# A change to a kernel

A Trainium2 kernel in raw Bass. Each change is traced through the code before it is run; then its result is given, and at the end why.

## The inputs

From the reference program:

~~~python
D_MODEL = 1024
BATCH = 1
SEQ = 512
DEPTH = 2
LRU_WIDTH = D_MODEL
LRU_BLOCKS = 8
LRU_BLOCK = LRU_WIDTH // LRU_BLOCKS
CONV_WIDTH = 4
LRU_C = 8.0
FOX_HEADS = 16
FOX_HEAD_DIM = D_MODEL // FOX_HEADS
FOX_WIDTH = FOX_HEADS * FOX_HEAD_DIM
FOX_BLOCK = 128
MLSTM_HEADS = 8
MLSTM_HEAD_DIM = D_MODEL // MLSTM_HEADS
MLSTM_WIDTH = MLSTM_HEADS * MLSTM_HEAD_DIM
MLSTM_CHUNK = 64
N_BRANCHES = 3
PEER_HEADS = 8
PEER_TOPK = 16
N_KEYS = 128
N_EXPERTS = N_KEYS * N_KEYS
PEER_QDIM = 256
PEER_HALF = PEER_QDIM // 2
PEER_BLOCK = 64
NORM_EPS = 1e-6
IN_SIZES = (LRU_WIDTH, 3 * FOX_WIDTH, FOX_HEADS, 3 * MLSTM_WIDTH, 2 * MLSTM_HEADS, MLSTM_WIDTH, N_BRANCHES * D_MODEL)
IN_COLS = LRU_WIDTH + 3 * FOX_WIDTH + FOX_HEADS + 3 * MLSTM_WIDTH + 2 * MLSTM_HEADS + MLSTM_WIDTH + N_BRANCHES * D_MODEL
kernel_name = 'hybrid_rglru_fox_mlstm_peer'
~~~

The reference program's inputs, by name, type and shape:

~~~text
x: float32 [1, 512, 1024]
norm1_w: float32 [2, 1024]
w_in: float32 [2, 1024, 11296]
lru_conv_w: float32 [2, 4, 1024]
lru_conv_b: float32 [2, 1024]
lru_wa: float32 [2, 8, 128, 128]
lru_ba: float32 [2, 1024]
lru_wx: float32 [2, 8, 128, 128]
lru_bx: float32 [2, 1024]
lru_lambda: float32 [2, 1024]
fox_fgate_b: float32 [2, 16]
mlstm_igate_b: float32 [2, 8]
mlstm_fgate_b: float32 [2, 8]
mlstm_norm_w: float32 [2, 1024]
merge_gate_b: float32 [2, 3072]
w_br_lru: float32 [2, 1024, 1024]
w_br_fox: float32 [2, 1024, 1024]
w_br_mlstm: float32 [2, 1024, 1024]
w_out: float32 [2, 1024, 1024]
norm2_w: float32 [2, 1024]
peer_wq: float32 [2, 1024, 2048]
peer_subkeys1: float32 [2, 128, 128]
peer_subkeys2: float32 [2, 128, 128]
peer_u: float32 [2, 16384, 1024]
peer_v: float32 [2, 16384, 1024]
final_norm_w: float32 [1024]
~~~

## The kernel

This version passes the check below. Parts that the changes do not touch are left out, as marked.

~~~python
from contextlib import ExitStack
from itertools import chain
import concourse.bass as bass
from concourse import mybir
import numpy as np
F32 = mybir.dt.float32
F32R = mybir.dt.float32r
I32 = mybir.dt.int32
U32 = mybir.dt.uint32
ALU = mybir.AluOpType
ACT = mybir.ActivationFunctionType
AX = mybir.AxisListType
ds = bass.ds
P = 128
SEQ = 512
D = 1024
DEPTH = 2
TT = SEQ // P
KC = D // P
EPS = 1e-6
FOX_H, FOX_D = 16, 64
ML_H, ML_D = 8, 128
CONV = 4
TOPK = 16
N_KEYS = 128
# ... lines 26 to 28 left out
C_LRU, C_FOX, C_FOXF = 0, D, D + 3 * D
C_ML = C_FOXF + FOX_H
C_MLI = C_ML + 3 * D
C_MLF = C_MLI + ML_H
C_O = C_MLF + ML_H
C_GATE = C_O + D
NROW = ML_H + FOX_H
I_ROW = 32
GATES = I_ROW + ML_H
DENSE = 3
# ... lines 39 to 45 stand in the diff
NG = 6
ROUNDS = dict(LRU=2, FV=2, MA=4, FQ=4, MV=2, MB=4, MO=2, MQ=4, MC=4, OUT=2, WQ=4, UE=NCHUNK // 4, VE=NCHUNK // 4)
NROUND = sum(ROUNDS.values())
ROUND0 = {p: sum(list(ROUNDS.values())[:n]) for n, p in enumerate(ROUNDS)}
NSTREAM = 4 * ROUND0["UE"]
LOADS = {p: n for p, n in ROUNDS.items() if p not in ("WQ", "UE")}
NLOAD = sum(LOADS.values())
LOAD0 = {p: sum(list(LOADS.values())[:n]) for n, p in enumerate(LOADS)}
DRAINS = {p: n for p, n in ROUNDS.items() if p != "VE"} | dict(ACC=1)
NDRAIN = sum(DRAINS.values())
# ... lines 56 to 62 stand in the diff
_at = 0
for _n, _w in (("conv_w", CONV * KC), ("conv_b", KC), ("ba", KC), ("bx", KC), ("gate_b", 3 * KC),
               ("lam", KC), ("nw", KC), ("fbias", 1), ("ibias", 1), ("sub", 2 * P), ("wgate", KC * GATES)):
# ... lines 66 to 69 left out
class Count:
    def __init__(self, sem, plan, credit=0):
        self.sem, self.plan, self.credit, self.start = sem, plan, credit, {}
        n = 0
        for phase, (iters, per) in plan.items():
            self.start[phase] = n
            n += iters * per
        self.total = n
    def at(self, L, phase, i, n):
        return L * self.total + i * self.plan[phase][1] + (self.start[phase] + n + self.credit)
class Chain:
    def __init__(self, eng, count, L, phase, i):
        self.eng, self.count, self.where, self.n = eng, count, (L, phase, i), 0
    def step(self, ins):
        ins.then_inc(self.count.sem, 1)
# ... lines 85 to 104 left out
def build(nc, x_in, w_stream, w_lru, pvec, nrows, fnorm, u_tab, v_tab, out):
    g_spill = nc.dram_tensor("g_spill", (NCHUNK // 4, P, 4 * ND), F32).ap()
    w_spill = nc.dram_tensor("w_spill", (NB, P, NCHUNK * WB), F32).ap()
    with ExitStack() as ctx:
        def sb(name, shape, dt=F32):
            return ctx.enter_context(nc.sbuf_tensor(name, shape, dt))
        def sem(name):
            return ctx.enter_context(nc.semaphore(name))
        bank = [ctx.enter_context(nc.psum_tensor(f"bank{b}", [P, SEQ], F32)) for b in range(2)]
# ... lines 114 to 116 left out
        vg_at = -(-nc.sbuf_base // 32) * 32
        vg = sb("vg", [P, 2 * KC, SEQ])
        hn_at = nc.sbuf_base
        hn = sb("hn", [P, TT, D])
        big_at = nc.sbuf_base
        big = sb("big", [P, 2 * KC, SEQ])
        att_at = nc.sbuf_base
# ... lines 124 to 129 stand in the diff
        y_lo = nc.alloc_sbuf_tensor_at("y_lo", [P, KC, SEQ], F32R, offset=big_at)
        m_hi = nc.alloc_sbuf_tensor_at("m_hi", [P, KC, SEQ], F32R, offset=vg_at)
        m_lo = nc.alloc_sbuf_tensor_at("m_lo", [P, KC, SEQ], F32R, offset=big_at + 4 * KC * SEQ)
        xT = sb("xT", [P, KC, SEQ], F32R)
        w_hi = [sb(f"w_hi{b}", [P, D], F32R) for b in range(2)]
        w_lo = [sb(f"w_lo{b}", [P, D], F32R) for b in range(2)]
        ring = [sb(f"ring{s}", [P, D]) for s in range(4)]
        pv = sb("pv", [P, PV_KEPT])
        nwb = sb("nwb", [P, D])
# ... lines 139 to 143 left out
        qk = sb("qk", [P, 4, SEQ])
# ... lines 145 to 151 left out
        iota_f = sb("iota_f", [P, TOPK])
# ... lines 153 to 158 left out
        iota_k = sb("iota_k", [P, N_KEYS])
# ... lines 160 to 172 left out
        vst = sb("vst", [P, TT, 2, P])
# ... lines 174 to 180 left out
        R = merged[:, 4:8, :]
        TI = og[:, 0:4, :]
        A = og[:, 4:8, :]
# ... lines 184 to 199 left out
        kval = bflat[:, 2048:2304].rearrange("p (g n) -> p g n", g=16)
        vals = bflat[:, 2304:3328].rearrange("p (t a n) -> p t a n", t=TT, n=TOPK)
        idxf = bflat[:, 3328:4352].rearrange("p (t a n) -> p t a n", t=TT, n=TOPK)
# ... lines 203 to 208 stand in the diff
        eqb = att[:, 1024:2048]
        tv = att[:, 2048:2176].rearrange("p (h n) -> p h n", h=PEER_H)
        posa = att[:, 2176:2304]
# ... lines 212 to 214 left out
        wts_s = att[:, 2816:2944]
# ... lines 216 to 219 left out
        posu = att[:, 3336:3464].bitcast(U32)
        posu2 = att[:, 3464:3720].bitcast(U32).rearrange("p (a n) -> p a n", a=2)
        vflat = vg[:, :, :].rearrange("p a n -> p (a n)")
# ... lines 223 to 232 stand in the diff
        cf = [att[:, n * ND:(n + 1) * ND] for n in range(2)]
        ch = [nc.alloc_sbuf_tensor_at(f"ch{n}", [P, ND], F32R, offset=att_at + 4 * (1024 + n * ND)) for n in range(2)]
        cl = [nc.alloc_sbuf_tensor_at(f"cl{n}", [P, ND], F32R, offset=big_at + 4 * (4 * ND + n * ND)) for n in range(2)]
        def pcol(name, a, b=None):
            c0 = PV_COLS[name][0]
            return pv[:, c0 + a:c0 + (a + 1 if b is None else b)]
# ... lines 239 to 250 left out
        proj_done = sem("proj_done")
        g_ready = [sem(f"g_ready{q}") for q in range(NG)]
        g_stored = [sem(f"g_stored{s}") for s in range(4)]
        g_loaded = [sem(f"g_loaded{z}") for z in range(2)]
# ... lines 255 to 261 stand in the diff
        pad_ready = sem("pad_ready")
        ms_final = sem("ms_final")
        sd_final = sem("sd_final")
# ... lines 265 to 267 left out
        work = [dict(N1=(1, 2), G=(1, int(b == 0)), LRU=(2, 2), COLS=(1, int(b >= 2)),
                     FQ=(4, (8, 8, 16, 22)[b]), MQ=(4, (4, 4, 6, 6)[b]), N2=(1, 2), WQ=(4, 1),
                     UT=(DENSE, int(b == 2)), UW=(WROUNDS, 2 * int(b < 2)), ACC=(1, 1))
                for b in range(4)]
        drained += [Count(drained_sem[4 + b], {p: n for p, n in work[b].items() if p != "UT"}, 1) for b in range(4)]
        filled = {4 + b: Count(sem(f"filled{4 + b}"), {p: n for p, n in work[b].items() if p != "ACC"}) for b in range(4)}
        one = lambda *names: {n: (1, 1) for n in names}
        layer_done = Count(sem("layer_done"), one("L"), 1)
        ms_ready = Count(sem("ms_ready"), one("N1", "N2"))
        sd_ready = Count(sem("sd_ready"), one("N1", "N2"))
        xh_ready = Count(sem("xh_ready"), dict(N1=(1, KC), N2=(1, KC)))
        split = dict(G=(1, 1), **{p: (n, 4) for p, n in ROUNDS.items() if p != "VE"})
        vsplit = dict(VE=(ROUNDS["VE"], 4))
        hi_done = Count(sem("hi_done"), split)
        split_ready = Count(sem("split_ready"), split)
        turned = Count(sem("turned"), dict(UE=(ROUNDS["UE"], 4)))
        vhi_done = Count(sem("vhi_done"), vsplit)
# ... lines 285 to 291 stand in the diff
        conv_done = Count(sem("conv_done"), dict(LRU=(2, 4)))
        la_ready = Count(sem("la_ready"), dict(LRU=(2, 1)))
        ea_ready = Count(sem("ea_ready"), dict(LRU=(2, 2)))
# ... lines 295 to 313 left out
        best_done = Count(sem("best_done"), dict(WQ=(4, 1)), 1)
        wsm_in = Count(sem("wsm_in"), dict(T=(TT, 1)))
# ... lines 316 to 321 stand in the diff
        cf_ready = Count(sem("cf_ready"), vsplit)
        ch_ready = Count(sem("ch_ready"), vsplit)
        cl_ready = Count(sem("cl_ready"), vsplit)
        dve_step = Count(sem("dve_step"), dict(
            N1=(1, 1), P=(1, 17), G=(1, 23), LRU=(2, 21), FQ=(4, 16), MQ=(4, 6),
            N2=(1, 5), WQ=(3, 82)))
        last_key_step = Count(sem("last_key_step"), dict(REST=(1, 88)))
        square_done = Count(sem("square_done"), dict(T=(TT, 1)), TT)
        choose_step = Count(sem("choose_step"), dict(T=(DENSE, 64)))
        sparse_step = Count(sem("sparse_step"), dict(S=(1, 68)))
        dve_total = dve_step.total
        def stand(eng):
            eng.sem_inc(waits_taken, 1)
# ... lines 335 to 340 left out
        def slots_done(L, phase, i, n):
            return 4 * rnd(L, phase, i) + (n + 4)
        block = ctx.enter_context(nc.Block())
        @block.sync
        def _(sp):
            sp.dma_start(x[:, :, :], x_in.rearrange("(t p) d -> p t d", p=P)).then_inc(x_loaded, 16)
            def load_round(L, r, src):
                for s in range(4):
                    sp.wait_ge(proj_done, 4 * (L * NROUND + r) + (s + 1))
                    sp.dma_start(ring[s][:, :], src(s)).then_inc(w_ready[s], 16)
            def query_round(L, i):
                for s in range(4):
                    sp.wait_ge(proj_done, slots_done(L, "WQ", i, s - 3))
                    src = w_stream[L * NSTREAM + (4 * i + (4 * ROUND0["WQ"] + s))].rearrange("(k b) n -> b k n", b=32)
                    for q in range(4):
                        sp.dma_start(ring[s][32 * q:32 * q + 32, :].rearrange("b (k n) -> b k n", k=4),
                                     src[:, :, 256 * q:256 * q + 256]).then_inc(wq_ready[s], 16)
# ... lines 358 to 368 stand in the diff
            def load_value(L, i, s):
                sp.dma_start(ring[s][:, :], v_tab[ds(L * N_KEYS * N_KEYS + 4 * P * i + s * P, P), :])\
                    .then_inc(w_ready[s], 16)
            def store_gelu(L, i, s):
                sp.wait_ge(drained_sem[s], drnd(L, "UE", i) + 2)
                sp.dma_start(g_spill[ds(i, 1), :, s * ND:(s + 1) * ND].rearrange("o p n -> (o p) n"), gst[s])\
                    .then_inc(g_stored[s], 16)
            def load_gelu(L, i, z):
                sp.dma_start(gin[z], g_spill[ds(i, 1), :, :].rearrange("o p (s n) -> (o p) s n", s=4))\
                    .then_inc(g_loaded[z], 16)
            def load_weights(i, q):
                sp.dma_start(win[q].rearrange("p b i t -> p b (i t)"),
                             w_spill[:, :, ds(4 * WB * i, 4 * WB)].rearrange("b p n -> p b n")).then_inc(w_loaded[q], 16)
            with sp.Fori(0, DEPTH) as L:
                with sp.Fori(0, ROUND0["WQ"]) as r:
                    load_round(L, r, lambda s: w_stream[L * NSTREAM + (4 * r + s)])
                with sp.Fori(0, ROUNDS["WQ"]) as i:
                    query_round(L, i)
# ... lines 387 to 395 stand in the diff
                    for z in range(2):
                        expert_round(L, 4 * b + (LEAD + 1 + 2 * z))
                        expert_round(L, 4 * b + (LEAD + 2 + 2 * z))
                        for w in range(2):
                            sp.wait_ge(drained_sem[4 + w], drained[4 + w].at(L, "UW", 4 * b, 4 * z + 4))
                            stand(sp)
                        sp.dma_start(w_spill[ds(2 * b + z, 1), :, :].rearrange("o p n -> (o p) n"), wst_at[z])\
                            .then_inc(w_stored[z], 16)
                for i in range(LEAD + 1 + WROUNDS, ROUNDS["UE"]):
                    expert_round(L, i)
                for z in range(2):
                    sp.wait_ge(w_stored[z], 16 * (NB // 2) * (L + 1) + 16)
                load_weights(0, 0)
                for s in range(4):
                    sp.wait_ge(g_stored[s], 16 * ROUNDS["UE"] * (L + 1))
                load_gelu(L, 0, 0)
                load_gelu(L, 1, 1)
# ... lines 413 to 419 stand in the diff
                    load_value(L, 0, s)
                for s in range(4):
                    store_gelu(L, ROUNDS["UE"] - 1, s)
                for s in range(4):
                    sp.wait_ge(proj_done, slots_done(L, "VE", 1, s - 3))
                    load_value(L, 1, s)
                for s in range(4):
                    sp.wait_ge(g_stored[s], 16 * ROUNDS["UE"] * (L + 1) + 16)
                stand(sp)
                def value_round(i, y, weights=True):
                    sp.wait_ge(cf_ready.sem, cf_ready.at(L, "VE", i, -4))
# ... lines 431 to 433 left out
                    for s in range(4):
                        sp.wait_ge(proj_done, slots_done(L, "VE", i, s - 3))
# ... lines 436 to 441 left out
            sp.wait_ge(layer_done.sem, DEPTH + 1)
            sp.dma_start(nwb[:, :], fnorm.partition_broadcast(P)).then_inc(fnw_loaded, 16)
            for t in range(TT):
                sp.wait_ge(out_ready, t + 1)
                sp.dma_start(out[t * P:(t + 1) * P, :], hn[:, t, :]).then_inc(out_done, 16)
            sp.wait_ge(out_done, 16 * TT)
        @block.gpsimd
        def _(pool):
# ... lines 450 to 454 left out
            nc.gpsimd.iota(iota_i[:, :], pattern=[[1, TOPK]], base=0, channel_multiplier=0).then_inc(pool_step, 1)
            nc.gpsimd.iota(iota_ki[:, :], pattern=[[1, N_KEYS]], base=0, channel_multiplier=0).then_inc(pool_step, 1)
# ... lines 457 to 463 left out
            nc.gpsimd.tensor_copy(iota_f[:, :], iota_i[:, :]).then_inc(consts_ready, 1)
            nc.gpsimd.tensor_copy(iota_k[:, :], iota_ki[:, :]).then_inc(consts_ready, 1)
# ... lines 466 to 470 left out
            def gather(L, table, n):
                if n >= NG:
                    pool.wait_ge(g_used.sem, g_used.at(L, "U", 0, n - NG + 1))
                stand(pool)
                nc.gpsimd.indirect_dma_start(
                    out=grow[n % NG], out_offset=None, in_=table,
                    in_offset=bass.IndirectOffsetOnAxis(ap=eidx[:, n % SLOTS:n % SLOTS + 1], axis=0))\
                    .then_inc(g_ready[n % NG], 16)
            def expert_low(L, r, s):
                pool.wait_ge(hi_done.sem, hi_done.at(L, "UE", r, s + 1))
# ... lines 481 to 493 left out
            def split_round(L, ph, i, slots=range(4)):
                for s in slots:
                    if ph == "WQ":
                        pool.wait_ge(wq_ready[s], 64 * (ROUNDS["WQ"] * L + i) + 64)
                    else:
                        pool.wait_ge(w_ready[s], loaded(L, ph, i))
                    pool.wait_ge(proj_done, slots_done(L, ph, i, s - 1))
# ... lines 501 to 504 left out
            with pool.Fori(0, DEPTH) as L:
# ... lines 506 to 512 left out
                with pool.Fori(0, 4) as i:
# ... lines 514 to 516 left out
                    nc.gpsimd.tensor_copy(sel[0:NROW, :, :], ident[0:NROW, ds(4 * i + ML_H, 4)]
                                          .unsqueeze(2).to_broadcast([NROW, 4, P])).then_inc(sel_ready.sem, 1)
# ... lines 519 to 522 left out
                with pool.Fori(0, 4) as i:
# ... lines 524 to 526 left out
                    stand(pool)
                    nc.gpsimd.tensor_copy(sel[:, 0:2, :], head_hot[:, ds(2 * i, 2)]
                                          .unsqueeze(2).to_broadcast([M_AT + ML_H, 2, P])).then_inc(sel_ready.sem, 1)
                    for s in range(4):
                        pool.wait_ge(drained[s].sem, drained[s].at(L, "MV", 1, 1))
                    stand(pool)
                    nc.gpsimd.tensor_copy(vst[:, :, :, :].rearrange("p t a n -> p t (a n)"),
                                          v_sb[:, :, ds(2 * P * i, 2 * P)]).then_inc(vst_ready.sem, 1)
                    split_round(L, "MQ", i, (2, 3))
                split_rounds(L, "MC")
                split_rounds(L, "OUT")
                split_rounds(L, "WQ")
                with pool.Fori(0, LEAD + 4) as r:
                    for c in range(4):
                        expert_low(L, r, c)
                pool.wait_ge(eidx_ready.sem, eidx_ready.at(L, "T", 0, 2))
                for n in range(NG):
                    gather(L, u_tab, n)
                n, used = NG, 0
                for c in range(4 * (LEAD + 4), 2 * NCHUNK):
                    if c < NCHUNK:
                        expert_low(L, c // 4, c % 4)
                    elif c % 2 == 0:
                        value_low(L, c // 4 - ROUNDS["UE"], c % 4)
                    for _ in range(used):
                        if n < 2 * SLOTS:
                            gather(L, u_tab if n < SLOTS else v_tab, n)
                            n += 1
                    used = ROWS[c]
                assert n == 2 * SLOTS
        @block.tensor
        def _(pe):
# ... lines 559 to 563 left out
            def transpose_norm(L, ph):
                for c in range(KC):
                    b = 4 + c % 4
                    fill_wait(b, L, ph, 0, c // 4)
                    for t in range(TT):
                        if c == 0:
                            pe.wait_ge(hn_ready.sem, hn_ready.at(L, ph, 0, t + 1))
# ... lines 571 to 589 left out
            def project(L, ph, i, s, x, low_wait=lambda: None):
                pe.wait_ge(split_ready.sem, split_ready.at(L, ph, i, s + 1))
                pe.wait_ge(drained_sem[s], drnd(L, ph, i) + 1)
                high_low(bank[s][:, :], lambda c: [w[s % 2][:, c * P:(c + 1) * P] for w in (w_hi, w_lo)], x, low_wait)\
                    .then_inc(proj_done, 1)
            def project_tokens(L, ph, i, hi, lo):
                for s in range(4):
# ... lines 597 to 608 left out
                    mm.then_inc(proj_done, 1)
# ... lines 610 to 620 left out
            with pe.Fori(0, DEPTH) as L:
# ... lines 622 to 624 left out
                high_low(bank[4][0:GATES, :], lambda c: [w[0][:, c * GATES:(c + 1) * GATES] for w in (w_hi, w_lo)],
                         x_parts(xl_mix), lambda: low_wait(L, "N1")).then_inc(filled[4].sem, 1)
# ... lines 627 to 782 left out
                    pe.wait_ge(hi_done.sem, hi_done.at(L, "UE", i, s + 1))
                    pe.wait_ge(drained_sem[(s + 2) % 4], drnd(L, "UE", i) + 1 + s // 2)
# ... lines 785 to 789 left out
                    pe.wait_ge(split_ready.sem, split_ready.at(L, "UE", i, s + 1))
# ... lines 791 to 795 left out
                    pe.wait_ge(drained_sem[s], drnd(L, "UE", 0) + 1)
# ... lines 797 to 801 left out
                    pe.wait_ge(chosen.sem, chosen.at(L, "T", d, 1))
# ... lines 803 to 805 left out
                        pe.wait_ge(hot_ready.sem, hot_ready.at(L, "UW", 8 * d, 0))
# ... lines 807 to 814 left out
                            pe.wait_ge(hot_ready.sem, hot_ready.at(L, "UW", k + 8 * d, s + 1))
# ... lines 816 to 849 left out
                last = ROUNDS["VE"] - 1
# ... lines 851 to 859 left out
        def _(act):
# ... lines 861 to 890 left out
            with act.Fori(0, DEPTH) as L:
                act.wait_ge(layer_done.sem, layer_done.at(L, "L", 0, 0))
# ... lines 893 to 898 left out
                act.wait_ge(hn_ready.sem, hn_ready.at(L, "N1", 0, TT))
# ... lines 900 to 902 left out
                    tile = lp[:, 0, :] if ph == "P" else rows[:, 1, :]
# ... lines 904 to 938 left out
                with act.Fori(0, 4) as i:
                    for s in range(4):
                        proj_wait(L, "FQ", i, s)
                        nc.scalar.activation(qk[:, s, :], bank[s][:, :], ACT.Copy,
                                             scale=FOX_D ** -0.5 if s % 2 == 0 else 1.0)\
# ... lines 944 to 946 left out
                    for kind, u in fox_steps():
# ... lines 948 to 965 left out
                        if kind == "Y":
                            act.wait_ge(filled[7].sem, filled[7].at(L, "FQ", i, n7 + 1))
                            nc.scalar.copy(yT[:, 2 * i + u, :], bank[7][:, :]).then_inc(drained_sem[7], 1)
# ... lines 969 to 988 left out
                with act.Fori(0, 4) as i:
# ... lines 990 to 992 left out
                    for s in range(4):
                        proj_wait(L, "MQ", i, s)
                        nc.scalar.activation(qk[:, s, :], bank[s][:, :], ACT.Copy,
                                             scale=ML_D ** -0.5 if s % 2 == 1 else 1.0)\
                            .then_inc(drained_sem[s], 1)
                        if s in (1, 2):
# ... lines 999 to 1002 left out
                            nc.scalar.copy(gb, bank[6][:, :]).then_inc(drained_sem[6], 1)
# ... lines 1004 to 1009 left out
                            for k in range(TT):
                                gs = gcol[:, k, ds(2 * i + p, 1)]
                                if k < TT - 1:
                                    nc.scalar.activation(E[:, p, k, P:SEQ - k * P], gb[:, (k + 1) * P:], ACT.Exp,
                                                         scale=-1.0, bias=gs)
                                nc.scalar.activation(E[:, p, k, 0:P], gdm[:, k, :], ACT.Exp, scale=-1.0, bias=gs)\
                                    .then_inc(dec_ready.sem, 1)
                    for p in range(2):
                        act.wait_ge(filled[6].sem, filled[6].at(L, "MQ", i, 3 + 2 * p))
                        nc.scalar.copy(hh[:, p, :], bank[6][:, :]).then_inc(drained_sem[6], 1)
# ... lines 1020 to 1031 left out
                    nc.scalar.copy(y_hi[:, ds(2 * i, 2), :], yT[:, ds(2 * i, 2), :]).then_inc(y_hi_ready.sem, 1)
                merge_gates(L, "MC", 2)
                evac_norm(L, "N2")
                with act.Fori(0, 4) as i:
                    for s in range(4):
                        proj_wait(L, "WQ", i, s)
                        nc.scalar.copy(qk[:, s, :], bank[s][:, :]).then_inc(drained_sem[s], 1)
# ... lines 1039 to 1044 left out
                def soft(t, w):
                    act.wait_ge(wsm_in.sem, wsm_in.at(L, "T", t, 1))
                    nc.scalar.activation(w, w, ACT.Exp).then_inc(wsm_out.sem, 1)
                def expert_high(i, s):
                    act.wait_ge(turned.sem, turned.at(L, "UE", i, s + 1))
                    act.wait_ge(proj_done, slots_done(L, "UE", i, s - 1))
                    nc.scalar.copy(w_hi[s % 2][:, :], ring[2 + s % 2][:, :]).then_inc(hi_done.sem, 1)
                def value_high(i, s):
                    act.wait_ge(w_ready[s], loaded(L, "VE", i))
                    act.wait_ge(proj_done, slots_done(L, "VE", i, s - 1))
                    nc.scalar.copy(w_hi[s % 2][:, :], ring[s][:, :]).then_inc(vhi_done.sem, 1)
                def gelu_of(i, s):
                    act.wait_ge(proj_done, slots_done(L, "UE", i, s + 1))
                    act.wait_ge(g_stored[s], 16 * (L * ROUNDS["UE"] + i) + 16)
                    nc.scalar.activation(gst[s], bank[s % 2][:, 0:ND], ACT.Gelu_apprx_tanh).then_inc(drained_sem[s], 1)
                def weights_out(k, s):
                    b, z, at = 4 + s % 2, k // 2 % 2, 16 * (k % 2) + 4 * s
                    if at == 0:
                        act.wait_ge(w_stored[z], 4 * (L * WROUNDS + k // 4 * 4) + 16)
# ... lines 1064 to 1071 stand in the diff
                            value_high(0, s - 2)
# ... lines 1073 to 1079 stand in the diff
                    expert_high(0, s)
                with act.Fori(0, LEAD - 1) as i:
                    round_of(i)
                soft(0, wts)
                round_of(LEAD - 1, tile=0)
                for d in range(DENSE):
                    for y in range(8):
                        if y == 7 and d == 0:
# ... lines 1088 to 1095 stand in the diff
                def coef_high(i, s):
                    act.wait_ge(cf_ready.sem, cf_ready.at(L, "VE", i, s + 1))
                    act.wait_ge(proj_done, slots_done(L, "VE", i, s - 1))
                    nc.scalar.copy(ch[s % 2][:, :], cf[s % 2]).then_inc(ch_ready.sem, 1)
# ... lines 1100 to 1106 left out
                act.wait_ge(g_used.sem, g_used.at(L, "V", 0, 0))
# ... lines 1108 to 1113 left out
        def _(dve):
            V = nc.vector
            dve.sem_inc(proj_done, 4)
# ... lines 1117 to 1135 left out
            def norm(L, ph, a):
                c = Chain(dve, dve_step, L, ph, 0)
                if a == 0:
                    dve.wait_ge(square_done.sem, square_done.at(L, "T", 0, 0))
# ... lines 1140 to 1148 left out
                for t in range(TT):
                    if a == 0:
                        ins = scale_rows(t, nwb[:, :])
                    else:
                        for q in range(4):
                            ins = scale_block(t, q)
                    ins.then_inc(hn_ready.sem, 1)
# ... lines 1156 to 1179 left out
            def merge(L, ph):
                with dve.Fori(0, 4) as i:
                    for j in range(2):
                        dve.wait_ge(proj_done, slots_done(L, ph, i, 3 + j))
# ... lines 1184 to 1201 left out
            with dve.Fori(0, DEPTH) as L:
# ... lines 1203 to 1211 left out
                dve.wait_ge(zexp_out.sem, zexp_out.at(L, "P", 0, 1))
# ... lines 1213 to 1254 left out
                with dve.Fori(0, 2) as i:
                    c = Chain(dve, dve_step, L, "LRU", i)
                    for k in range(CONV):
                        for s in range(4):
# ... lines 1259 to 1261 left out
                            src = xpad[:, ds(4 * i + s, 1), k:k + SEQ]
# ... lines 1263 to 1265 left out
                            else:
                                ins = V.scalar_tensor_tensor(out=xc[:, s, :], in0=src, scalar=w, in1=xc[:, s, :],
# ... lines 1268 to 1274 left out
                    for s in range(4):
                        b = 4 + 2 * (s % 2)
                        dve.wait_ge(drained_sem[b], drained[b].at(L, "LRU", i, s // 2 + 1))
                        ins = V.tensor_scalar(R[:, s, :], R[:, s, :], 1.0, dcol(nsp, 4 * i + s), ALU.add, ALU.mult)
# ... lines 1279 to 1294 left out
                    for s in range(4):
                        ins = V.tensor_tensor_scan(yT[:, 4 * i + s, :], A[:, s, :], TI[:, s, :], 0.0, ALU.mult, ALU.add)
# ... lines 1297 to 1400 left out
                with dve.Fori(0, 2) as i:
                    dve.wait_ge(proj_done, slots_done(L, "OUT", i, 4))
# ... lines 1403 to 1420 left out
                def best_keys(c, i, t0, t1):
                    yield from top16(c, keys, kval, kidx, [TT * s + t for s in range(4) for t in range(t0, t1)])
                    for dst, src in ((vals, kval), (idxf, kidx)):
                        by_tile = src.rearrange("p (s t) n -> p t s n", t=TT)
                        c.step(V.tensor_copy(dst[:, t0:t1, ds(4 * i, 4), :],
                                             by_tile[:, t0:t1, :, :]))
                    c.wait()
                    stand(dve)
                    yield
                LAST = ROUNDS["WQ"] - 1
# ... lines 1431 to 1442 left out
                last_keys = Chain(dve, last_key_step, L, "REST", 0)
                full = [P, HH, TOPK, TOPK]
                small = [P, PEER_H, TOPK]
                def choose(t, w):
# ... lines 1447 to 1450 left out
                    for part in range(2):
# ... lines 1452 to 1468 left out
                        if part == 0 and t:
                            last = 0 if sparse else t - 1
                            dve.wait_ge(filled[6].sem, filled[6].at(L, "UT", last, 1))
# ... lines 1472 to 1478 stand in the diff
                            c.step(V.tensor_tensor(eq4, eq4, i4[:, hs, half, :].unsqueeze(2).to_broadcast(full), ALU.mult))
                            c.wait()
# ... lines 1481 to 1484 left out
                        if sparse:
                            c.step(V.tensor_scalar(e2[:, ks], e2[:, ks], first_expert[:, :], None, ALU.add))
                            c.wait()
                            V.scalar_tensor_tensor(out=eidx[:, ks], in0=e1[:, ks], scalar=float(N_KEYS), in1=e2[:, ks],
                                                   op0=ALU.mult, op1=ALU.add).then_inc(eidx_ready.sem, 1)
                        yield
                    w3 = w.rearrange("p (h n) -> p h n", h=PEER_H)
                    V.tensor_tensor(w3, tv, tv[:, :, 0:1].to_broadcast(small), ALU.subtract).then_inc(wsm_in.sem, 1)
                    yield
                    dve.wait_ge(wsm_out.sem, wsm_out.at(L, "T", (0, 2, 3, 1)[t], 1))
# ... lines 1495 to 1498 left out
                    ins = V.tensor_tensor(w3, w3, ssum.unsqueeze(2).to_broadcast(small), ALU.mult)
                    if sparse:
                        c.step(ins)
                        c.wait()
                        dve.wait_ge(gact_ready.sem, gact_ready.at(L, "V", 0, 1))
                        c.step(V.tensor_tensor(coef, gact, wts_s, ALU.mult))
                        c.wait()
                    else:
                        ins.then_inc(chosen.sem, 1)
                    c.close()
                    yield
                KEYS_PIECES = 6
                PIECES = 2 * 14 + 2
                BEFORE_SOFT = PIECES - 1
                def advance(pieces, count):
# ... lines 1514 to 1530 stand in the diff
                    advance(first, pieces[n - 2])
                    turn(n)
                def one_hots(k, s):
                    b, at = s % 2, 16 * (k % 8) + 4 * s
# ... lines 1535 to 1553 stand in the diff
                def add_row(n):
                    dve.wait_ge(g_ready[(SLOTS + n) % NG], landed(SLOTS + n))
                    dve.wait_ge(g_used.sem, g_used.at(L, "V", 0, n))
                    V.scalar_tensor_tensor(out=pair[:, :], in0=grow[(SLOTS + n) % NG], scalar=coef[:, n:n + 1],
                                           in1=pair[:, :] if n else x[:, SP_T, :], op0=ALU.mult, op1=ALU.add)\
                        .then_inc(g_used.sem, 1)
                used = 0
                sparse_choice = choose(SP_T, wts_s)
                upto = KEYS_PIECES + BEFORE_SOFT
                pieces = [shares(upto, 16), [0] * 16 + shares(upto, 14) + [0, 1], [0] * 32 + shares(upto, 30) + [0, 1]]
                choices = [chain(best_keys(last_keys, LAST, SP_T, SP_T + 1), sparse_choice),
                           chain(best_keys(last_keys, LAST, 1, 2), choose(1, wts)),
                           chain(best_keys(last_keys, LAST, 2, 3), choose(2, wts))]
                for n in range(4 * LEAD, NCHUNK):
                    turn(n)
                    j = n - 4 * LEAD
                    if j < 4 * WROUNDS:
                        one_hots(j // 4, j % 4)
                    for choice, steps in zip(choices, pieces):
                        advance(choice, sum(steps[j:j + 1]))
                    for _ in range(ROWS[n]):
                        dot(used)
                        used += 1
# ... lines 1577 to 1579 left out
                def coefs(i, s):
                    q = i % 4
                    dve.wait_ge(g_loaded[i % 2], 16 * (L * (ROUNDS["VE"] // 2) + i // 2 + 1))
                    dve.wait_ge(w_loaded[q], 16 * (L * (ROUNDS["VE"] // 4) + i // 4 + 1))
# ... lines 1584 to 1588 left out
                def coefs_low(i, s):
                    dve.wait_ge(ch_ready.sem, ch_ready.at(L, "VE", i, s + 1))
                    dve.wait_ge(proj_done, slots_done(L, "VE", i, s - 1))
# ... lines 1592 to 1597 left out
                used = 0
# ... lines 1599 to 1613 left out
                dve.wait_ge(proj_done, slots_done(L, "VE", ROUNDS["VE"] - 1, 4))
# ... lines 1615 to 1617 left out
                dve.wait_ge(g_used.sem, g_used.at(L, "V", 0, SLOTS))
                V.tensor_copy(x[:, SP_T, :], pair[:, :]).then_inc(drained_sem[2], 1)
                dve.wait_ge(drained_sem[2], drnd(L, "ACC", 0) + 2)
                dve.sem_inc(drained_sem[3], 1)
                square_sum(SP_T).then_inc(square_done.sem, 1)
# ... lines 1623 to 1683 left out
    for L in range(DEPTH):
# ... lines 1685 to 1695 left out
        both = np.stack([np.asarray(lru_wa[L]), np.asarray(lru_wx[L])], axis=1)
# ... lines 1697 to 1713 left out
~~~

## The check

Each version is built for the chip and then run in the instruction-level simulator with its race detector on. The run must end, and the outputs must be finite and agree with the reference within bounds. A version can fail by a data race, a semaphore race, a deadlock, NaN or inf, wrong values, a read of memory that it has not written, or a refusal by the build. The simulator fills memory that was never written with NaN and refuses most reads of bytes that still belong to an earlier tile.

## Change 1, to the kernel above

~~~diff
--- before.py
+++ after.py
@@ -39,7 +39,7 @@
 ND = DENSE * P
 SP_T = TT - 1
 NCHUNK = N_KEYS
-LEAD = 4
+LEAD = 6
 WROUNDS = 8 * DENSE
 WB = 32
 NB = ND // WB
@@ -56,7 +56,7 @@
 DRAIN0 = {p: sum(list(DRAINS.values())[:n]) for n, p in enumerate(DRAINS)}
 def shares(total, over):
     return [total * (k + 1) // over - total * k // over for k in range(over)]
-ROWS = [0] * (4 * LEAD + 16) + shares(8, 16) + shares(24, 32) + shares(62, 32) + shares(34, 16) \
+ROWS = [0] * (4 * LEAD + 14) + shares(18, 18) + shares(40, 32) + shares(54, 32) + shares(16, 8) \
     + [0] * 4 + shares(SLOTS, NCHUNK - 4)
 assert len(ROWS) == 2 * NCHUNK and sum(ROWS[:NCHUNK]) == SLOTS
 PV_COLS = {}
@@ -124,6 +124,7 @@
         att = sb("att", [P, 8192])
         xl_mix = nc.alloc_sbuf_tensor_at("xl_mix", [P, TT, D], F32R, offset=hn_at)
         xl_peer = nc.alloc_sbuf_tensor_at("xl_peer", [P, TT, D], F32R, offset=vg_at)
+        x_last = nc.alloc_sbuf_tensor_at("x_last", [P, D], F32, offset=vg_at + 4 * SP_T * D)
         x = sb("x", [P, TT, D])
         y_hi_lru = nc.alloc_sbuf_tensor_at("y_hi_lru", [P, KC, SEQ], F32R, offset=att_at)
         y_hi = nc.alloc_sbuf_tensor_at("y_hi", [P, KC, SEQ], F32R, offset=vg_at + 4 * KC * SEQ)
@@ -203,6 +204,7 @@
         kidx = bflat[:, 4352:4608].bitcast(U32).rearrange("p (g n) -> p g n", g=16)
         eidx = bflat[:, 4608:4736].bitcast(U32)
         grow = [hn[:, n, :] for n in range(3)] + [bflat[:, 5120 + n * D:5120 + (n + 1) * D] for n in range(3)]
+        raw = [ring[0], ring[1], hn[:, SP_T, :], x_last]
         HH = PEER_H // 2
         HS = SLOTS // 2
         cand = att[:, 0:1024].rearrange("p (h n) -> p h n", h=HH)
@@ -223,10 +225,11 @@
         wst_at = [vflat[:, 4096:8192], att[:, 4096:8192]]
         wst = [a.rearrange("p (i t) -> p i t", t=WB) for a in wst_at]
         win = [a[:, at:at + 4 * ND].rearrange("p (b i t) -> p b i t", b=NB, t=WB) for a in wst_at for at in (0, 2048)]
-        hot = qk[:, :, :].rearrange("p (z b) n -> p z b n", z=2)
-        hot2 = [hot[:, 0, b, :].rearrange("p (t n) -> p t n", n=N_KEYS) for b in range(2)]
-        hot1 = [hot[:, 1, b, :].rearrange("p (t n) -> p t n", n=N_KEYS) for b in range(2)]
+        hot = [qk[:, 2 * b:2 * b + 2, :].rearrange("p z (t n) -> p z t n", n=N_KEYS) for b in range(2)]
+        hot1, hot2 = ([hot[b][:, z, :, :] for b in range(2)] for z in range(2))
         pickT = bank[6][:, 0:3 * P].rearrange("p (a k) -> p a k", a=3)
+        pickw = vst[:, 0, 0, :]
+        iota_p = bank[6][:, 3 * P:4 * P]
         gst = [gst_all[:, n * ND:(n + 1) * ND] for n in range(4)]
         gin = [qk[:, :, :].rearrange("p a n -> p (a n)")[:, 0:4 * ND].rearrange("p (s n) -> p s n", s=4),
                bflat[:, 0:4 * ND].rearrange("p (s n) -> p s n", s=4)]
@@ -255,7 +258,7 @@
         w_stored = [sem(f"w_stored{z}") for z in range(2)]
         w_loaded = [sem(f"w_loaded{q}") for q in range(4)]
         wq_ready = [sem(f"wq_ready{s}") for s in range(4)]
-        u_ready = [sem(f"u_ready{z}") for z in range(2)]
+        u_ready = [sem(f"u_ready{s}") for s in range(4)]
         out_done = sem("out_done")
         out_ready = sem("out_ready")
         waits_taken = sem("waits_taken")
@@ -285,7 +288,7 @@
         vlo_ready = [Count(sem(f"vlo_ready{b}"), dict(VE=(ROUNDS["VE"], 2))) for b in range(2)]
         y_hi_ready = Count(sem("y_hi_ready"), dict(LRU=(2, 1), FQ=(4, 2), MQ=(4, 1), MC=(4, 1)))
         y_lo_ready = Count(sem("y_lo_ready"), dict(LRU=(1, 1), FQ=(4, 1), MQ=(4, 1), MC=(4, 1)))
-        hn_ready = Count(sem("hn_ready"), dict(N1=(1, TT), N2=(1, TT + 1)))
+        hn_ready = Count(sem("hn_ready"), dict(N1=(1, TT), N2=(1, TT + 2)))
         zexp_in = Count(sem("zexp_in"), one("P", "G"))
         zexp_out = Count(sem("zexp_out"), one("P", "G"))
         rows_ready = Count(sem("rows_ready"), dict(G=(1, 3)))
@@ -316,6 +319,8 @@
         wsm_out = Count(sem("wsm_out"), dict(T=(TT, 1)))
         chosen = Count(sem("chosen"), dict(T=(DENSE, 1)))
         eidx_ready = Count(sem("eidx_ready"), dict(T=(1, 2)))
+        pickw_ready = Count(sem("pickw_ready"), dict(T=(DENSE, 1)))
+        ones_ready = Count(sem("ones_ready"), dict(UW=(WROUNDS, 4)))
         hot_ready = Count(sem("hot_ready"), dict(UW=(WROUNDS, 4)))
         g_used = Count(sem("g_used"), dict(U=(1, SLOTS), V=(1, SLOTS)))
         gact_ready = Count(sem("gact_ready"), one("V"))
@@ -358,11 +363,11 @@
             def load_expert(L, i, s):
                 src = u_tab[ds(L * N_KEYS * N_KEYS + 4 * P * i + s * P, P), :].rearrange("(e a) d -> a e d", a=32)
                 for q in range(4):
-                    sp.dma_start(ring[s % 2][32 * q:32 * q + 32, :].rearrange("a (e d) -> a e d", e=4),
-                                 src[:, :, 256 * q:256 * q + 256]).then_inc(u_ready[s % 2], 16)
+                    sp.dma_start(raw[s][32 * q:32 * q + 32, :].rearrange("a (e d) -> a e d", e=4),
+                                 src[:, :, 256 * q:256 * q + 256]).then_inc(u_ready[s], 16)
             def expert_round(L, i, store=True):
                 for s in range(4):
-                    sp.wait_ge(turned.sem, turned.at(L, "UE", i, s - 1))
+                    sp.wait_ge(turned.sem, turned.at(L, "UE", i, s - 3))
                     load_expert(L, i, s)
                     if store:
                         store_gelu(L, i - 1, s)
@@ -387,9 +392,9 @@
                 for s in range(2):
                     sp.wait_ge(split_ready.sem, split_ready.at(L, "UE", 0, s - 3))
                     load_expert(L, 0, s)
-                for s in range(2, 4):
-                    sp.wait_ge(turned.sem, turned.at(L, "UE", 0, s - 1))
-                    load_expert(L, 0, s)
+                load_expert(L, 0, 2)
+                sp.wait_ge(proj_done, slots_done(L, "UE", 0, 0))
+                load_expert(L, 0, 3)
                 with sp.Fori(1, LEAD + 1) as i:
                     expert_round(L, i)
                 with sp.Fori(0, NB // 2) as b:
@@ -413,7 +418,7 @@
                 for i in range(1, 4):
                     load_weights(i, i)
                 for s in range(2):
-                    sp.wait_ge(turned.sem, turned.at(L, "UE", ROUNDS["UE"] - 1, s + 3))
+                    sp.wait_ge(turned.sem, turned.at(L, "UE", ROUNDS["UE"] - 1, s + 1))
                     load_value(L, 0, s)
                 for s in range(2, 4):
                     sp.wait_ge(split_ready.sem, split_ready.at(L, "UE", ROUNDS["UE"] - 1, s + 1))
@@ -1064,8 +1069,21 @@
                     act.wait_ge(filled[b].sem, filled[b].at(L, "UW", k, s // 2 + 1))
                     nc.scalar.copy(wst[z][:, :, at:at + 4].rearrange("p i t -> p t i"),
                                    bank[b][:, :].rearrange("p (t i) -> p t i", t=4)).then_inc(drained_sem[b], 1)
-                def round_of(i, last=False, weights=lambda s: None, tile=DENSE):
-                    for s in range(4):
+                def scale_hot(k, s):
+                    b, at = s % 2, 16 * (k % 8) + 4 * s
+                    if k % 8 == 0 and s == 0:
+                        act.wait_ge(filled[6].sem, filled[6].at(L, "UT", k // 8, 1))
+                        nc.scalar.copy(pickw, pickT[:, 2, :]).then_inc(pickw_ready.sem, 1)
+                        act.wait_ge(pickw_ready.sem, pickw_ready.at(L, "T", k // 8, 1))
+                    act.wait_ge(ones_ready.sem, ones_ready.at(L, "UW", k, s + 1))
+                    for j in range(4):
+                        ins = nc.scalar.activation(hot1[b][:, j, :], hot1[b][:, j, :], ACT.Copy,
+                                                   scale=pickw[:, at + j:at + j + 1])
+                    ins.then_inc(hot_ready.sem, 1)
+                def round_of(i, last=False, k=None, tile=DENSE):
+                    for s in range(4):
+                        if k is not None:
+                            scale_hot(k, s)
                         if s < 2:
                             expert_high(i, s + 2)
                         elif last:
@@ -1073,7 +1091,8 @@
                         elif s == 2 or tile == DENSE:
                             expert_high(i + 1, s - 2)
                         gelu_of(i, s)
-                        weights(s)
+                        if k is not None:
+                            weights_out(k, s)
                     if tile < DENSE:
                         expert_high(i + 1, 1)
                 for s in range(2):
@@ -1088,8 +1107,7 @@
                             soft(1, wts_s)
                         if y == 7 and d < DENSE - 1:
                             soft(d + 2, wts)
-                        round_of(LEAD + 8 * d + y, weights=lambda s: weights_out(8 * d + y, s),
-                                 tile=DENSE if y < 7 else d + 1)
+                        round_of(LEAD + 8 * d + y, k=8 * d + y, tile=DENSE if y < 7 else d + 1)
                 with act.Fori(LEAD + WROUNDS, ROUNDS["UE"] - 1) as i:
                     round_of(i)
                 round_of(ROUNDS["UE"] - 1, last=True)
@@ -1472,7 +1490,7 @@
                         for half, (pos, e) in enumerate(((posa, e1), (posb, e2))):
                             eq3 = eqb.rearrange("p (k n) -> p k n", n=TOPK)
                             c.step(V.tensor_tensor(eq3, pos[:, ks].unsqueeze(2).to_broadcast([P, HS, TOPK]),
-                                                   iota_f[:, :].unsqueeze(1).to_broadcast([P, HS, TOPK]), ALU.is_equal))
+                                                   iota_p[:, 0:TOPK].unsqueeze(1).to_broadcast([P, HS, TOPK]), ALU.is_equal))
                             c.wait()
                             yield
                             eq4 = eqb.rearrange("p (h k n) -> p h k n", h=HH, n=TOPK)
@@ -1514,17 +1532,19 @@
                     for _ in range(count):
                         next(pieces)
                 def turn(n):
-                    dve.wait_ge(u_ready[n % 2], 64 * (NCHUNK // 2 * L + n // 2 + 1))
+                    dve.wait_ge(u_ready[n % 4], 64 * (NCHUNK // 4 * L + n // 4 + 1))
                     dve.wait_ge(split_ready.sem, split_ready.at(L, "UE", 0, n - 1))
                     V.transpose(ring[2 + n % 2][:, :].rearrange("p (c e a) -> p c e a", c=KC, e=4),
-                                ring[n % 2][:, :].rearrange("p (e c b) -> p c e b", e=4, b=32)).then_inc(turned.sem, 1)
+                                raw[n % 4][:, :].rearrange("p (e c b) -> p c e b", e=4, b=32)).then_inc(turned.sem, 1)
                 turn(0)
                 keys_wait(LAST)
                 for s in range(2, 4):
                     dve.wait_ge(drained_sem[s], drnd(L, "UE", 0) + 1)
+                V.tensor_copy(iota_p, iota_k[:, :]).then_inc(hn_ready.sem, 1)
                 V.scalar_tensor_tensor(out=pair[:, :], in0=x[:, SP_T, :], scalar=stat[:, 3, SP_T:SP_T + 1], in1=nwb[:, :],
                                        op0=ALU.mult, op1=ALU.mult).then_inc(hn_ready.sem, 1)
                 turn(1)
+                dve.wait_ge(hn_ready.sem, hn_ready.at(L, "N2", 0, TT + 2))
                 first = chain(best_keys(last_keys, LAST, 0, 1), choose(0, wts))
                 pieces = shares(KEYS_PIECES + BEFORE_SOFT, 4 * LEAD - 4) + [0, 1]
                 for n in range(2, 4 * LEAD):
@@ -1535,19 +1555,16 @@
                     dve.wait_ge(filled[4 + b].sem, filled[4 + b].at(L, "UW", k, s // 2))
                     if k % 8 == 0 and s == 0:
                         dve.wait_ge(filled[6].sem, filled[6].at(L, "UT", k // 8, 1))
-                    V.tensor_tensor(hot2[b], pickT[:, 1, at:at + 4].unsqueeze(2).to_broadcast([P, 4, N_KEYS]),
-                                    iota_k[:, :].unsqueeze(1).to_broadcast([P, 4, N_KEYS]), ALU.is_equal)
-                    for j in range(4):
-                        ins = V.scalar_tensor_tensor(
-                            out=hot1[b][:, j, :], in0=iota_k[:, :], scalar=pickT[:, 0, at + j:at + j + 1],
-                            in1=pickT[:, 2, at + j:at + j + 1].to_broadcast([P, N_KEYS]), op0=ALU.is_equal, op1=ALU.mult)
-                    ins.then_inc(hot_ready.sem, 1)
+                    for z in range(2):
+                        ins = V.tensor_tensor(hot[b][:, z, :, :], pickT[:, z, at:at + 4].unsqueeze(2).to_broadcast([P, 4, N_KEYS]),
+                                              iota_k[:, :].unsqueeze(1).to_broadcast([P, 4, N_KEYS]), ALU.is_equal)
+                    ins.then_inc(ones_ready.sem, 1)
                 def landed(n):
                     return 16 * (L * -(-(2 * SLOTS - n % NG) // NG) + n // NG + 1)
                 def dot(n):
                     dve.wait_ge(g_ready[n % NG], landed(n))
                     if n == 0:
-                        dve.wait_ge(hn_ready.sem, hn_ready.at(L, "N2", 0, TT + 1))
+                        dve.wait_ge(hn_ready.sem, hn_ready.at(L, "N2", 0, TT + 2))
                     V.scalar_tensor_tensor(out=grow[n % NG], in0=grow[n % NG], scalar=1.0, in1=pair[:, :],
                                            op0=ALU.mult, op1=ALU.mult, accum_out=actv[:, n:n + 1])\
                         .then_inc(g_used.sem, 1)
~~~

### Trace

1. Diff inventory.
- `LEAD` goes 4→6. `ROWS` becomes 38 zeros, then shares(18,18), (40,32), (54,32), (16,8).
- `x_last` aliases vg words 3072–4095. `raw` = ring[0], ring[1], hn tile 3, x_last.
- `hot`, `hot1`, `hot2` are re-viewed in qk. `pickw` is in vst. `iota_p` is bank 6 columns 384–511.
- `u_ready` has four semaphores. `hn_ready` N2 has TT+2 increments. `pickw_ready` and `ones_ready` are new.
- SP expert loads run four deep, and the value-load wait changes from s+3 to s+1.
- ACT gains `scale_hot`, and `round_of` takes `k`.
- DVE: choose reads `iota_p`, turn reads `raw[n % 4]`, a copy writes `iota_p`, and one_hots is two compares.

2. ROWS arithmetic. 38+18+32+32+8 = 128, and 18+40+54+16 = 128 = SLOTS, so the assertion holds. shares(18,18) is all ones, so ROWS[38] = 1 and ROWS[39] = 1. The old table had 32 zeros, then shares(8,16) = 0,1,0,1…, so its first row was at 33.

3. Expert load ring. Chunk 4i+s waits for `turned.at(L,"UE",i,s-3)` = 4i+s-3 turns, so chunk n-4, the last user of the same raw slot, is turned. For i=1, s=0 that is 1 turn. For i=31, s=3 it is 124 turns, chunks 0..123, and chunk 127 reuses slot 3 after 123. Each slot gets 4·16 = 64 per load. turn waits for 64·(32L + n//4 + 1), and no two loads of a slot overlap. The counts agree.

4. x_last and xl_peer. `load_expert(L,0,3)` follows a wait for `slots_done(L,"UE",0,0)`, which is every WQ projection. UE works on ND = 384 tokens. Whether xl_peer tile 3 is unread by UE depends on left-out lines; the [P,TT,D] shape suggests tile order. wst_at[0] starts at word 4096, past x_last. hn tile 3 is outside `grow`, which takes hn 0..2, and its load follows the split waits of WQ's last round, which come after the norm transposes. No overlap is visible.

5. Value load. ring[0] was last read by turn(124), and the wait asks for 125 turns. ring[1] was last read by turn(125), and the wait asks for 126. Both are exact.

6. hn_ready. N1 gives 4. N2 gives 4, then the iota_p and pair increments, for 6. Both waits use TT+2, so the full count covers both writers. iota_p is written after `keys_wait(LAST)`. Its body is left out, but `keys` evidently sits apart from the banks, since drains of banks 4–7 are counted for WQ.

7. iota_p against PE in bank 6. UT(d) waits for chosen(d). choose(t) with t > 0 waits for `filled[6]` of UT t-1 (0 for the sparse tile) in part 0, before its `iota_p` compares. The reads of choose(1) and the sparse choice thus fall between UT(0) and UT(1), and those of choose(2) between UT(1) and UT(2). PE writes only pickT columns 0–383, and first_mm clears bits, not data. The constant survives.

8. Operand rules. one_hots has one PSUM input and one SBUF input. choose has SBUF pos and PSUM iota_p. At most one tensor input is in PSUM, which is legal. `scale=pickw[:, col]` is a [P,1] SBUF pointer.

9. hot handoff. DVE ones_ready leads to the ACT in-place scale, then hot_ready, then PE. DVE rewrites hot[b] after filled UW, which implies hot_ready. pickT's next writer waits for hot_ready at 32d, which implies all DVE readers are done through ones_ready. Closed by that chain.

10. Do ACT and DVE meet in bank 6? `nc.scalar.copy(pickw, pickT[:, 2, :])` and the first one_hots both wait only for the same filled[6] value. Nothing orders the two reads, and choose also reads iota_p there. The Trainium skill's PSUM page says reads against reads on one bank and quadrant also collide. Whether the simulator's detector reports two readers is not shown. This stays a possible fault.

11. Does ACT's new wait make a cycle by itself? At ACT step n, scale_hot needs DVE's one_hots at n, which needs turn(n) (splits through n-2) and PE's use of hot from n-2. ACT has already made highs through n+1. No cycle there.

12. Gathers against dots. Pool runs `with pool.Fori(0, LEAD + 4) as r: for c in range(4): expert_low(L, r, c)`. With LEAD=6 that is 10 rounds, chunks 0..39, all before `eidx_ready` and the first `gather`. `expert_low(L,9,3)` waits for `hi_done.at(L,"UE",9,4)`. That count comes from ACT `expert_high(9,3)`, which waits for `turned.at(L,"UE",9,4)` = 40, thus for turn(39).

13. DVE's side. In the loop at n=38, `turn(38)` runs, then one_hots(3,2), then the choice pieces, then `for _ in range(ROWS[38])` gives one `dot(0)`. `dot(0)` waits for `g_ready[0]` ≥ `landed(0)` = 16. Gather 0 makes the first increment of g_ready[0], and Pool issues it after expert_low for chunk 39. turn(39) is the next DVE iteration, behind dot(0) in DVE's queue. So DVE waits for Pool, Pool for ACT, and ACT for DVE.

14. Could another path break it? turned is incremented only by turn, and hi_done for UE chunk 39 only by expert_high(9,3). Pool's queue is in order, and `gather(L, u_tab, 0)` stands after the loop. Old values for comparison: Pool split chunks 0..31 first and dot(0) came at n=33, after turn(31) to turn(33), so it ran. The new 4·LEAD+14 = 38 is below 4·(LEAD+4) = 40, where the old 4·LEAD+16 matched it. The cycle is closed.

15. Later gathers. `used` starts at 0 at c=40, so two rows are never credited. 253 ≥ 250 still meets the final assertion, and slack of 4 rows would have sufficed at rates up to 2. No second fault there.

16. Weighing. The three-engine cycle at n=38 in layer 0 is certain on every schedule. The unordered reads of bank 6 at n=24 are earlier but depend on whether two readers are reported. The forecast is that the run stops with DVE on g_ready[0], Pool on hi_done and ACT on turned.

Verdict before the run: it deadlocks (chance of passing: 3 in 100).

### Result

The version failed with a data race.

~~~text
PsumBankConflict: PSUM bank conflict (core 0): Activation READ(bank6) and the earlier DVE READ(bank6) both use PSUM bank 6, partitions 0-31, and nothing orders them: the earlier instruction is DVE instruction #947 and engine Activation is only synchronized with DVE instructions through #945.
Prior Instruction I-15006 : DVE TensorTensor out=[dt.float32@qk_set+1536:[[2048, 128], [1, 512]]] in=[dt.float32@bank6_set+132:[[512, 128], [1, 4], [0, 128]], dt.float32@iota_k_set:[[128, 128], [0, 4], [1, 128]]] op=AluOpType.is_equal  update:S[ones_ready]++1
Current Instruction I-10075 : ACT TensorCopy wait:S[filled6]>=R[Activation_tmp_10072] out=[dt.float32@vst_set:[[1024, 128], [1, 128]]] in=[dt.float32@bank6_set+256:[[512, 128], [1, 128]]]  update:S[pickw_ready]++1
~~~

## Trying a fix

Step 10 found it: `bank6_set+256` is ACT's `pickw` copy and `bank6_set+132` is DVE's second compare, #947, while ACT is ordered only through #945. One engine must make both reads. Steps 12 to 14 found a second fault, a deadlock from rows at 38 and 39, mended too.

~~~diff
--- before.py
+++ after.py
@@ -57,5 +57,5 @@
 def shares(total, over):
     return [total * (k + 1) // over - total * k // over for k in range(over)]
-ROWS = [0] * (4 * LEAD + 14) + shares(18, 18) + shares(40, 32) + shares(54, 32) + shares(16, 8) \
+ROWS = [0] * (4 * LEAD + 16) + shares(18, 16) + shares(40, 32) + shares(54, 32) + shares(16, 8) \
     + [0] * 4 + shares(SLOTS, NCHUNK - 4)
 assert len(ROWS) == 2 * NCHUNK and sum(ROWS[:NCHUNK]) == SLOTS
@@ -1073,6 +1073,4 @@
                     b, at = s % 2, 16 * (k % 8) + 4 * s
                     if k % 8 == 0 and s == 0:
-                        act.wait_ge(filled[6].sem, filled[6].at(L, "UT", k // 8, 1))
-                        nc.scalar.copy(pickw, pickT[:, 2, :]).then_inc(pickw_ready.sem, 1)
                         act.wait_ge(pickw_ready.sem, pickw_ready.at(L, "T", k // 8, 1))
                     act.wait_ge(ones_ready.sem, ones_ready.at(L, "UW", k, s + 1))
@@ -1556,4 +1554,5 @@
                     if k % 8 == 0 and s == 0:
                         dve.wait_ge(filled[6].sem, filled[6].at(L, "UT", k // 8, 1))
+                        V.tensor_copy(pickw, pickT[:, 2, :]).then_inc(pickw_ready.sem, 1)
                     for z in range(2):
                         ins = V.tensor_tensor(hot[b][:, z, :, :], pickT[:, z, at:at + 4].unsqueeze(2).to_broadcast([P, 4, N_KEYS]),
~~~

DVE now makes every read of bank 6 here, and ACT takes `pickw` through `pickw_ready`. The next overwrite follows UT, whose `hot_ready` wait likely covers all of ACT's scalings. A DVE wait on ACT's copy would deadlock, since ACT first needs `turn(25)`. The first half of `ROWS` still has 128 entries and sum 128, and `dot(0)` moves to n=40, after `turn(39)` and `eidx_ready`. The left-out readers of `xl_peer` remain the main risk. Chance of passing: 70 in 100.

The patched version passed the check.

The pass confirms that one reader of bank 6 clears the conflict. It tested both mends only together, so the `ROWS` edit is not proven, and the patched version was not run on a chip.

The patch cures the fault and gives up ACT's copy. "One engine must make both reads" is too strong: sound order would also do. "Rows at 38 and 39" blames too much: `turn(39)` precedes row 39. A DVE wait on ACT's copy closes a cycle only if it stands before `turn(25)`; placed after `turn(25)` and before the next reads of bank 6, it closes no such cycle. The wait on `hot_ready` for PE is printed, but that it precedes the next write of `pickT` rests on left-out lines. Shortening Pool's `LEAD + 4` loop alone would not mend row 38: by the printed piece counts, `shares(35, 16)` has taken 32 pieces at n=38, and the second `eidx_ready`, which Pool needs before gather 0, comes with piece 34 at n=39.

## Why change 1 failed

The deciding rule is in the Trainium skill's PSUM page and in the message: two engines on one bank × quadrant conflict, reads against reads and disjoint columns included. A shared wait on `filled[6]` orders each reader after PE and neither after the other. Before the change DVE alone read `pickT`.

A chip would be harmed whenever the two reads overlap in time: the page measured ScalarE reads colliding with VectorE reads on 20 of 20 executes, with error 1004 and mostly wrong data.

The trace in hindsight. Step 10 found the pair of reads but left it open: "Whether the simulator's detector reports two readers is not shown". The result reports two reads as a conflict. Steps 10 and 16 took the first call of `one_hots`, at n=24, for the open one. That call is ordered by turn(25), for which ACT waits in `expert_high(i + 1, 1)`, so the open call is s=1 at n=25.

Step 16 then ranked the cycle at n=38 above it as "certain". The missing order is a fact of the code too, and it is met earlier.

The cycle of steps 12 to 14 holds on paper, but no run reached it: the first one stopped before n=38, and the patched version has no row before n=40.

Step 15 miscounted: 256 rows less 2 before c=40 and 2 in the last entry leave 252, not 253, still above 250.

To carry over. When a change gives a second engine a read of a PSUM bank that another engine keeps reading, look for an order between each of the new reads and every access of the other engine, before or after, to the same bank and quadrant, since a shared wait on the producer orders neither reader and disjoint columns do not help.
